# A change to a kernel

A Trainium2 kernel in raw Bass. Each change is traced through the code before it is run; then its result is given, and at the end why.

## The inputs

From the reference program:

~~~python
D_MODEL = 1024
BATCH = 1
SEQ = 512
DEPTH = 1
RET_HEADS = 4
RET_DK = 256
RET_DV = 512
RET_QK = RET_HEADS * RET_DK
RET_V = RET_HEADS * RET_DV
RET_CHUNK = 128
ROPE_BASE = 10000.0
LRU_WIDTH = 1536
LRU_BLOCKS = 8
LRU_BLOCK = LRU_WIDTH // LRU_BLOCKS
CONV_WIDTH = 4
LRU_C = 8.0
N_GROUPS = 4
EXPERTS_PER_GROUP = 8
N_EXPERTS = N_GROUPS * EXPERTS_PER_GROUP
TOP_K = 2
D_EXPERT = 512
MOE_ROWS = 128
IN_WIDTHS = (RET_QK, RET_QK, RET_V, RET_V, LRU_WIDTH, LRU_WIDTH, 2 * D_MODEL)
LN_EPS = 1e-5
DEEPNORM_ALPHA = (2.0 * DEPTH) ** 0.25
DEEPNORM_BETA = (8.0 * DEPTH) ** -0.25
kernel_name = 'hybrid_retention_rglru_hmoe_deepnorm'
~~~

The reference program's inputs, by name, type and shape:

~~~text
x: float32 [1, 512, 1024]
w_in: float32 [1, 1024, 11264]
b_merge: float32 [1, 2048]
conv_w: float32 [1, 4, 1536]
conv_b: float32 [1, 1536]
w_rg_r: float32 [1, 8, 192, 192]
b_rg_r: float32 [1, 1536]
w_rg_i: float32 [1, 8, 192, 192]
b_rg_i: float32 [1, 1536]
lru_lambda: float32 [1, 1536]
w_ret_o: float32 [1, 2048, 1024]
w_lru_o: float32 [1, 1536, 1024]
w_out: float32 [1, 1024, 1024]
ln1_g: float32 [1, 1024]
ln1_b: float32 [1, 1024]
w_group: float32 [1, 1024, 4]
b_group: float32 [1, 4]
w_exp_router: float32 [1, 1024, 32]
b_exp_router: float32 [1, 32]
w_e_gate: float32 [1, 32, 1024, 512]
w_e_up: float32 [1, 32, 1024, 512]
w_e_down: float32 [1, 32, 512, 1024]
ln2_g: float32 [1, 1024]
ln2_b: float32 [1, 1024]
~~~

## The kernel

This version passes the check below. Parts that the changes do not touch are left out, as marked.

~~~python
from contextlib import ExitStack
import numpy as np
import concourse.bass as bass
from concourse import mybir
F32 = mybir.dt.float32
F32R = mybir.dt.float32r
BF16 = mybir.dt.bfloat16
I32, U32 = mybir.dt.int32, mybir.dt.uint32
ALU = mybir.AluOpType
ACT = mybir.ActivationFunctionType
AX = mybir.AxisListType.X
ds = bass.ds
P = 128
TOKENS, D = 512, 1024
TT = TOKENS // P
# ... lines 16 to 19 left out
GROUPS, PER_GROUP, EXPERTS, FE = 4, 8, 32, 512
# ... lines 21 to 27 left out
ROWS = 64
BLOCKS = TOKENS // ROWS
MAX_OVERFLOW = (2 * TOKENS) // ROWS - 1
LIST_COLS = BLOCKS * EXPERTS
OVER = (BLOCKS - 1) * EXPERTS
NO_ROW = 4096
NEAR = 4
def by_rows(ap):
    return ap.rearrange("q (p b) -> q b p", b=NEAR)
def stored_rows(ap):
    return ap.rearrange("q (b p) -> q b p", b=NEAR)
V_CONV_W, V_CONV_B, V_BR, V_BI, V_LAM, V_MERGE, V_ROWS = 0, 48, 60, 72, 84, 96, 112
RING = 4
U_LRU = 0
U_GREC = U_LRU + 24
U_LO = U_GREC + 8
U_QK0 = U_LO + 16
U_HEAD = U_QK0 + 4
U_LAST = U_HEAD + 48
U_GRET = U_LAST + 8
U_RET3 = U_GRET + 8
U_OUT = U_RET3 + 4
U_END = U_OUT + 8
MRING = 21
M_END = 6 * EXPERTS
# ... lines 53 to 60 stand in the diff
        self.at = (base, i, per, ring)
        self.n = base + j + per * i
        self.j = j
        self.slot = (base + j) % ring
        self.fill = (base + j) // ring + (per // ring) * i + 1
    def ahead(self, d):
        base, i, per, ring = self.at
        return Unit(base, self.j + d, i, per, ring)
class Steps:
    def __init__(self, eng, sem):
        self.eng, self.sem, self.done, self.more = eng, sem, 0, 0
    def __call__(self, ins):
        ins.then_inc(self.sem, 1)
        self.done += 1
# ... lines 75 to 81 left out
def layer(nc, io, out):
    ctx = ExitStack()
    with ctx:
        BASE = 16896
        ctx.enter_context(nc.sbuf_tensor("fence", [P, 53000], F32))
        def at(name, kb, shape, dt=F32):
            return nc.alloc_sbuf_tensor_at(name, shape, dt, offset=BASE + int(kb * 1024))
        def sem(name):
            return ctx.enter_context(nc.semaphore(name))
        bank = ctx.enter_context(nc.psum_tensor("bank", [P, 8, 512], F32))
# ... lines 92 to 110 left out
        ret_hi, ret_lo = at("ret_hi", 112, [P, 4, TOKENS], F32R), at("ret_lo", 120, [P, 4, TOKENS], F32R)
        qk_hi, qk_lo = at("qk_hi", 128, [P, 4, TOKENS], F32R), at("qk_lo", 136, [P, 4, TOKENS], F32R)
        v_hi, v_lo = at("v_hi", 144, [P, TT, DV], F32R), at("v_lo", 152, [P, TT, DV], F32R)
        normed = at("normed", 160, [P, TT, DV])
        gated = at("gated", 168, [P, 4, TOKENS])
        rope = at("rope", 176, [P, 2, TOKENS])
        decay = at("decay", 180, [P, HEADS, TOKENS])
        rope_a, rope_b = at("rope_a", 188, [P, TOKENS]), at("rope_b", 190, [P, TOKENS])
        rope_o = at("rope_o", 192, [P, 4, TOKENS])
        g_ret = at("g_ret", 176, [P, KD, TOKENS])
        mrg = [at("mrg_01", 160, [P, 2, 2, KD, P], F32R), at("mrg_23", 80, [P, 2, 2, KD, P], F32R)]
        wo_hi = at("wo_hi", 0, [P, 2, KD, D // 2], F32R)
        wo_lo = [at("wo_lo0", 144, [P, KD, D // 2], F32R), at("wo_lo1", 128, [P, KD, D // 2], F32R)]
        ln1 = at("ln1", 32, [P, 2, D])
# ... lines 125 to 131 stand in the diff
        y_hi, y_lo = at("y_hi", 134, [P, D // 2], F32R), at("y_lo", 140, [P, D // 2], F32R)
        xg = at("xg", 136, [P, D])
        ht, ht_last = at("ht", 201, [P, FE // P, ROWS]), at("ht_last", 202, [P, FE // P, ROWS])
        iota_t = at("iota_t", 142, [P, TOKENS])
        pick_last = at("pick_last", 130, [P, TOKENS], F32R)
        y_hi_last, y_lo_last = at("y_hi_last", 136, [P, D // 2], F32R), at("y_lo_last", 138, [P, D // 2], F32R)
        lists_w = at("lists_w", 203, [P, LIST_COLS], I32)
        z_end = [bank[:, b:b + 2, :] for b in (2, 6, 0, 4)]
        bank_x = bank[:, 4, :].rearrange("p (k n) -> p k n", n=ROWS)
        bank_t = bank[:, 5, 0:FE // P * ROWS].rearrange("p (k n) -> p k n", n=ROWS)
        ln2 = at("ln2", 40, [P, 2, D])
        unused = at("unused", 144, [P, D])
        ident_r = at("ident_r", 148, [P, P], F32R)
        x2_hi, x2_lo = at("x2_hi", 0, [P, TT, D], F32R), at("x2_lo", 48, [P, TT, D], F32R)
# ... lines 146 to 162 left out
        first_x, first_t, first_w = small("first_x", EXPERTS, I32), small("first_t", EXPERTS), small("first_w", EXPERTS)
# ... lines 164 to 167 left out
        def rt(name, shape, dt=F32, size=4):
            t = at(name, rt_kb[0], [P, shape], dt)
            rt_kb[0] += (shape * size + 31) // 32 * 32 / 1024
# ... lines 171 to 178 left out
        ids = at("ids", 136, [P, 2 * TT, 2 * EXPERTS])
# ... lines 180 to 211 left out
        proj_ok, z_ok, x2_var, x2_std, x2_ok = (sem(n) for n in ("proj_ok", "z_ok", "x2_var", "x2_std", "x2_ok"))
# ... lines 213 to 220 left out
        m_loaded = [sem(f"m_loaded{k}") for k in range(MRING)]
        m_done = sem("m_done")
        xg_in, xe_turned, xe_ok = sem("xg_in"), sem("xe_turned"), sem("xe_ok")
        m_silu, h_ok, h_turned, ht_ok = sem("m_silu"), sem("h_ok"), sem("h_turned"), sem("ht_ok")
        pick_ok, yhi_ok, ylo_ok, z_made, z_added = sem("pick_ok"), sem("yhi_ok"), sem("ylo_ok"), sem("z_made"), sem("z_added")
        ovf_in, cur_w_ok, marks = sem("ovf_in"), sem("cur_w_ok"), sem("marks")
        pe_marks, x_idx_set = sem("pe_marks"), sem("x_idx_set")
        ln2_in = sem("ln2_in")
        f_mean, f_squares, f_std, f_ok, stored = (sem(n) for n in ("f_mean", "f_squares", "f_std", "f_ok", "stored"))
        eps_set, z_redone = sem("eps_set"), sem("z_redone")
        x2_hi_ok, x2_split = sem("x2_hi_ok"), sem("x2_split")
        w_in = io["w_in"][0].rearrange("(k p) n -> p k n", p=P)
        w_lru = io["w_lru_o"][0].rearrange("(k p) n -> p k n", p=P)
        w_ret = io["w_ret_o"][0].rearrange("(k p) n -> p k n", p=P)
# ... lines 235 to 241 stand in the diff
            return v.rearrange("a n -> (a n)").partition_broadcast(P)
        block = ctx.enter_context(nc.Block())
        @block.sync
        def _(sp):
            def load(u, dst_cols, src, k):
                sp.wait_ge(split_done, u.n + 1)
                dst = raw[:, u.slot, 0:dst_cols].rearrange("p (k n) -> p k n", k=k)
                sp.dma_start(dst, src).then_inc(loaded[u.slot], 16)
            def load_cols(u, col):
                load(u, 1024, w_in[:, :, ds(col, P)] if not isinstance(col, int) else w_in[:, :, col:col + P], KD)
            load_cols(Unit(U_LRU), OFF_U)
            for t in range(TT):
                if t == 2:
                    load_cols(Unit(U_LRU, 1), OFF_U + P)
                sp.dma_start(x_rows[:, t, :], x_view[t]).then_inc(x_in[t], 16)
            def load_gates(s):
                sp.wait_ge(rg_split, s + 1)
                for g, w in enumerate((io["w_rg_r"][0], io["w_rg_i"][0])):
                    a = w[ds(2 * s, 1)].rearrange("a i o -> (a i) o")
                    b = w[ds(2 * s + 1, 1)].rearrange("a i o -> (a i) o")
                    for rows, part, block in ((slice(0, P), 0, a[0:128]), (slice(0, 64), 2, a[128:192])):
                        for dst, src in [(0, slice(0, BLOCK))] if g == 0 else [(BLOCK, slice(P, BLOCK)), (BLOCK + 64, slice(0, P))]:
                            sp.dma_start(rg_raw[rows, part, dst:dst + src.stop - src.start], block[:, src]).then_inc(rg_in, 16)
                    for rows, part, block in ((slice(64, P), 2, b[0:64]), (slice(0, P), 1, b[64:192])):
                        for dst, src in [(BLOCK, slice(0, BLOCK))] if g == 0 else [(0, slice(64, BLOCK)), (P, slice(0, 64))]:
                            sp.dma_start(rg_raw[rows, part, dst:dst + src.stop - src.start], block[:, src]).then_inc(rg_in, 16)
# ... lines 268 to 282 left out
            with sp.Fori(0, 4) as i:
                for cc in range(2):
                    for part_k in range(2):
                        load(Unit(U_LO, 2 * cc + part_k, i, 4), 768, w_lru[:, 6 * part_k:6 * part_k + 6, ds(i * 256 + cc * P, P)], 6)
# ... lines 287 to 289 left out
            def load_vg(h, u):
                for j in range(4):
                    load(u.ahead(j), 1024, w_in[:, 2 * j:2 * j + 2, ds(h * DV + OFF_V, DV)] if not isinstance(h, int)
# ... lines 293 to 295 left out
            def load_ret(h, u):
                for j in range(4):
                    rows = w_ret[:, ds(4 * h, 4), 256 * j:256 * j + 256] if not isinstance(h, int) else w_ret[:, 4 * h:4 * h + 4, 256 * j:256 * j + 256]
                    load(u.ahead(j), 1024, rows, 4)
            sp.wait_ge(lru_split, WT + 3)
            sp.wait_ge(conv_split, WT)
            sp.dma_start(rope[:, :, :], io["rope"].rearrange("a p n -> p a n")).then_inc(tables_in, 16)
            sp.dma_start(decay[:, :, :], io["decay"].rearrange("h p n -> p h n")).then_inc(tables_in, 16)
            sp.wait_ge(rg_done, 24 + 6)
            w_rt_v = w_rt[:, :].rearrange("p (k n) -> p k n", k=KD)
            for a in range(KD // NEAR):
                ks, rows_a = slice(NEAR * a, NEAR * a + NEAR), slice(P * NEAR * a, P * NEAR * (a + 1))
                sp.dma_start(w_rt_v[:, ks, 0:GROUPS], io["w_group"][0][rows_a].rearrange("(p b) n -> p b n", b=NEAR)).then_inc(router_in, 16)
                sp.dma_start(w_rt_v[:, ks, GROUPS:36], io["w_exp_router"][0][rows_a].rearrange("(p b) n -> p b n", b=NEAR)).then_inc(router_in, 16)
            sp.dma_start(b_rt[:, 0:GROUPS], row(io["b_group"])).then_inc(router_in, 16)
            sp.dma_start(b_rt[:, GROUPS:36], row(io["b_exp_router"])).then_inc(router_in, 16)
# ... lines 312 to 318 left out
                load_cols(Unit(U_GRET, k), OFF_MERGE + P * k)
            load_ret(HEADS - 1, Unit(U_RET3))
            for k in range(KD):
                u = Unit(U_OUT, k)
                sp.wait_ge(split_done, u.n + 1)
                sp.dma_start(raw[:, u.slot, :], w_out[k]).then_inc(loaded[u.slot], 16)
            def load_x2(t):
                sp.wait_ge(units_done, U_RET3 + t + 1 + RING)
                sp.dma_start(x2[:, t, :], x_view[t]).then_inc(res_in, 16)
            for t in (0, 1):
                load_x2(t)
            sp.wait_ge(split_done, U_OUT + 6 + RING)
            sp.dma_start(ln1[:, 0, :], row(io["ln1_g"])).then_inc(ln1_in, 16)
            sp.wait_ge(qk_split, 4 * HEADS)
# ... lines 333 to 368 stand in the diff
            sp.wait_ge(ovf_ready, 1)
            n_over = sp.value_load(ovf_row[0:1, 32:33], min_val=0, max_val=MAX_OVERFLOW)
            with sp.If(n_over > 0):
                sp.wait_ge(scattered, 16 * 16)
                for half in (0, ROWS):
                    sp.dma_start(lists[half:half + ROWS, :], list_dram.rearrange("(p n) a -> p (n a)", p=ROWS)).then_inc(lists_in, 16)
                    sp.dma_start(lists_w[half:half + ROWS, :], list_w_dram.rearrange("(p n) a -> p (n a)", p=ROWS)).then_inc(lists_in, 16)
                with sp.Fori(0, MAX_OVERFLOW) as j:
                    with sp.If(n_over > j):
                        e = sp.value_load(ovf_row[0:1, ds(j + 16, 1)], min_val=0, max_val=EXPERTS - 1)
# ... lines 379 to 389 stand in the diff
                    sp.dma_start(out_view[t], x2[:, t, :]).then_inc(stored, 16)
                else:
                    for half in range(2):
                        sp.wait_ge(f_ok, 2 * t + half + 1)
                        cols = slice(512 * half, 512 * half + 512)
                        sp.dma_start(out_view[t][:, cols], x2[:, t, cols]).then_inc(stored, 16)
            sp.wait_ge(stored, 16 * (TT + 1))
        @block.gpsimd
        def _(pool):
            steps = Steps(pool, pool_steps)
            pool.memset(ident[:, :], 0.0).then_inc(ident_ok, 1)
            pool.wait_ge(ident_ok, 1)
            pool.affine_select(out=ident[:, :], in_=ident[:, :], compare_op=ALU.not_equal, fill=1.0, base=0,
                               pattern=[[-1, P]], channel_multiplier=1).then_inc(ident_ok, 1)
# ... lines 404 to 414 left out
            pool.wait_ge(proj_ok, 2 * TT)
# ... lines 416 to 418 left out
            pool.iota(over_c[:, :], pattern=[[1, OVER]], base=EXPERTS, channel_multiplier=0, allow_small_or_imprecise_dtypes=True)
# ... lines 420 to 436 left out
            for e in range(1, EXPERTS):
# ... lines 438 to 442 left out
            with pool.If(n_over > 0):
# ... lines 444 to 449 left out
                pool.wait_ge(z_made, 4 * LAST)
                with pool.Fori(0, MAX_OVERFLOW) as j:
                    with pool.If(n_over > j):
                        col = pool.value_load(ovf_row[0:1, ds(j, 1)], min_val=0, max_val=LIST_COLS - 1)
                        pool.wait_ge(xe_turned, j + EXPERTS)
                        pool.wait_ge(xg_in, 16 * j + 16 * (EXPERTS - 1))
                        pool.tensor_copy(x_idx[0:ROWS, :], lists[0:ROWS, ds(col, 1)]).then_inc(x_idx_set, 1)
# ... lines 457 to 460 left out
        def _(act):
            def copy(dst, src):
                return act.activation(dst, src, ACT.Copy)
# ... lines 464 to 474 left out
            for name, r, n in vectors:
                src = io[name][0]
                src = src.rearrange("k (t p) -> (k t) p", p=P) if name == "conv_w" else src.rearrange("(t p) -> t p", p=P)
                act.dma_start(vec_rows[r:r + n, :], src).then_inc(vec_in, 16)
# ... lines 479 to 487 left out
            def tail_gates(s, b):
                def gate(dst, g, j, x, where, first):
                    act.wait_ge(rg_done, 6 * s + where + 6)
                    bias = cur_v[dst:dst + x.shape[0], b, 5 + g, j:j + 1]
                    ins = act.activation((r_t, i_t)[g][dst:dst + x.shape[0], j, :], x, ACT.Sigmoid, bias=bias)
# ... lines 493 to 588 left out
            def act_vg(h, u):
# ... lines 590 to 602 left out
                for j in range(4):
                    split_hi(u.ahead(4 + j + 3))
                    done(u.ahead(4 + j))
                    act.activation(gated[:, j, :], bank[:, 4 + j, :], ACT.Silu).then_inc(silu_ok, 1)
# ... lines 607 to 665 left out
            def order_rows(dst, given):
                for a in range(KD // NEAR):
                    cols = slice(P * NEAR * a, P * NEAR * (a + 1))
                    last = copy(stored_rows(dst[:, cols]), by_rows(given[:, cols]))
                return last
            act.wait_ge(ln1_in, 32)
            order_rows(ln1[:, 1, :], ln1_b_in).then_inc(ln1_ordered, 1)
            for t in range(TT):
                if t:
                    x2t_out(t - 1)
                act.wait_ge(x2_var, t + 1)
                act.activation(scale_v[:, 0:1], mv[:, 1:2], ACT.Sqrt).then_inc(x2_std, 1)
            x2t_out(TT - 1)
            act.wait_ge(exp_ok, 1)
            act.activation(res[:, 8:28], res[:, 8:28], ACT.Exp).then_inc(exp_ok, 1)
            def xe_out(s):
                act.wait_ge(xe_turned, s + 1)
                copy(xe[:, :, :], bank_x[:, :, :]).then_inc(xe_ok, 1)
            def finished(n):
                act.wait_ge(m_done, n + 1)
# ... lines 686 to 693 stand in the diff
            def y_high(n, b, dst, w):
                finished(n + 1)
                act.activation(stored_rows(dst[:, :]), by_rows(bank[:, b, :]), ACT.Identity, scale=w).then_inc(yhi_ok, 1)
            act.wait_ge(picked, 1)
            for half in range(2):
                copy(rows_0[:, 256 * half:256 * half + 256], bank[:, 4, 256 * half:256 * half + 256]).then_inc(rows_ok, 1)
            act.wait_ge(xe_turned, 1)
            for half, ok in enumerate((xe_ok, xe_rest)):
                copy(xe[:, 4 * half:4 * half + 4, :], bank[:, 5, :].rearrange("p (k h n) -> p h k n", h=2, n=ROWS)[:, half, :, :]).then_inc(ok, 1)
            act.wait_ge(x2_stored, 16 * TT)
            for t in range(TT):
                act.activation(x2[:, t, :], x2[:, t, :], ACT.Copy, scale=ALPHA).then_inc(x2a_ok, 1)
            gate_rows(gu_unit(0), 0)
            xe_out(1)
            act.wait_ge(ovf_ready, 1)
            ht_out(0, ht)
            act.wait_ge(first_ready, 1)
            for e in range(LAST - 1):
                gate_rows(gu_unit(e + 1), e + 1)
                xe_out(e + 2)
                y_high(down_unit(e), 1, y_hi, first_w[:, e:e + 1])
                ht_out(e + 1, ht)
            def rows_high(t):
                finished(gu_unit(LAST - 1))
                act.wait_ge(z_added, 4 * (LAST - 2) + t + 1)
# ... lines 719 to 721 left out
            gate_rows(gu_unit(LAST), LAST)
            ht_out(LAST, ht_last)
            rows_high(2)
            y_high(down_unit(LAST - 1), 1, y_hi, first_w[:, LAST - 1:LAST])
            rows_high(3)
            y_high(down_unit(LAST), 4, y_hi_last, first_w[:, LAST:LAST + 1])
            act.wait_ge(ovf_ready, 1)
            n_over = act.value_load(ovf_row[0:1, 32:33], min_val=0, max_val=MAX_OVERFLOW)
            with act.If(n_over > 0):
                with act.Fori(0, MAX_OVERFLOW) as j:
                    with act.If(n_over > j):
                        xe_out(j + EXPERTS)
                        gate_rows(6 * j + M_END, j + EXPERTS)
                        ht_out(j + EXPERTS, ht)
                        act.wait_ge(cur_w_ok, 2 * j + 2)
                        y_high(6 * j + (M_END + 4), 1, y_hi, cur_w[:, 0:1])
# ... lines 738 to 740 left out
            for t in range(TT):
                mean, squares, std = (stats[:, 12 * t + x:12 * t + x + 1] for x in range(1, 4))
                scratch = unused[:, :].rearrange("q (c n) -> q c n", c=2)
                act.wait_ge(z_made, 4 * (LAST - 1) + t + 1)
# ... lines 745 to 751 left out
        def _(dve):
            step = Steps(dve, dve_steps)
            def tt(dst, a, b, op):
                return dve.tensor_tensor(dst, a, b, op)
# ... lines 756 to 788 left out
            tt(mag, lam, neg, ALU.max).then_inc(lam_e, 1)
# ... lines 790 to 794 left out
            step(tt(s, s, e, ALU.mult))
            step.wait()
            step(tt(s2, s, s, ALU.mult))
# ... lines 798 to 808 left out
            def gated_input(s, j):
                dve.wait_ge(gates_ok, 6 * s + 2 * j + 2 + 6)
                tt(i_t[:, j, :], i_t[:, j, :], conv[:, j, :], ALU.mult).then_inc(conv_read, 1)
            def tail(s, b, j):
# ... lines 813 to 818 left out
                step(tt(iv, iv, sq, ALU.mult))
# ... lines 820 to 823 left out
                tt(sq, sq, gelu_at(b, j), ALU.mult).then_inc(tail_ok, 1)
            def lru_parts(s):
# ... lines 826 to 828 left out
                for j in range(3):
                    k = 3 * s + j
                    at_k = slice(k, k + 1) if isinstance(k, int) else ds(k, 1)
# ... lines 832 to 844 left out
            def block_vectors(s, b):
                step(dve.tensor_scalar(cur_rate[:, 6 * b:6 * b + 3], rate[:, ds(3 * s, 3)], 1.0, None, ALU.mult))
                step(dve.tensor_scalar(cur_rate[:, 6 * b + 3:6 * b + 6], rate[:, ds(3 * s, 3)], -2.0, None, ALU.mult))
                step.wait()
                dve.tensor_scalar(cur_v[:, b, :, :], vec_k[:, :, ds(3 * s, 3)], 1.0, None, ALU.mult).then_inc(cur_ok, 1)
# ... lines 850 to 901 left out
            with dve.Fori(0, 4) as i:
                for cc in range(2):
# ... lines 904 to 906 left out
                    m = merge[:, ds(2 * i + cc, 1), :].rearrange("p a n -> p (a n)")
                    tt(m, m, bank[:, cc, :], ALU.mult).then_inc(lo_ok, 1)
            def rotate(h, a):
                cos, sin = rope[:, 0, :], rope[:, 1, :]
                for x, (f, g, op) in enumerate(((cos, sin, ALU.subtract), (sin, cos, ALU.add))):
                    if not (isinstance(h, int) and h == 0 and a + x == 0):
                        dve.wait_ge(roped, 4 * h + a + x)
                    step(tt(rope_a[:, :], bank[:, a, :], f, ALU.mult))
                    step(tt(rope_b[:, :], bank[:, a + 1, :], g, ALU.mult))
                    step.wait()
                    tt(rope_o[:, a + x, :], rope_a[:, :], rope_b[:, :], op).then_inc(roped, 1)
# ... lines 918 to 921 left out
            def ret_turned(h):
                for j in range(4):
                    dve.wait_ge(turned, 4 * h + j + 1 + 4)
                    tt(gated[:, j, :], bank[:, 4 + j, :], gated[:, j, :], ALU.mult).then_inc(retf_ok, 1)
# ... lines 926 to 946 left out
            def dve_vg(h, u):
# ... lines 948 to 952 left out
                d = decay[:, h, :] if isinstance(h, int) else decay[:, ds(h, 1), :].rearrange("p a n -> p (a n)")
# ... lines 954 to 957 left out
                for k, (a, b) in enumerate(spans):
                    dve.wait_ge(scored, 4 * h + k + 1 + 4)
                    tt(p_f[:, a:b], bank[:, k, 0:b - a], d[:, 0:b - a], ALU.mult).then_inc(masked_ok, 1)
                for k, (a, b) in enumerate(spans):
# ... lines 962 to 968 left out
            def moments(parts, var, std, rstd, n):
                for x, part_ap in enumerate(parts):
# ... lines 971 to 984 left out
            with dve.Fori(0, HEADS - 1) as h:
# ... lines 986 to 988 left out
                for j in range(4):
# ... lines 990 to 992 left out
                    for k in (2 * j, 2 * j + 1):
                        dve.wait_ge(ret_out, 8 * h + k + 1)
                        tt(acc[:, k, :], acc[:, k, :], bank[:, 4 + k % 4, :], ALU.add).then_inc(ret_out, 1)
# ... lines 996 to 1014 left out
            for j in range(4):
# ... lines 1016 to 1020 left out
                for k in pair:
                    dve.wait_ge(acc_ok, k + 1)
                    tt(g_ret[:, k, :], g_ret[:, k, :], bank[:, 4 + k % 4, :], ALU.mult).then_inc(ret_out, 1)
                for k in pair:
                    dve.wait_ge(ret_out, 8 * HEADS + k + 1)
                    tt(acc[:, k, :], acc[:, k, :], g_ret[:, k, :], ALU.add).then_inc(merged, 1)
# ... lines 1027 to 1057 left out
            for half in range(2):
                for t in range(TT):
                    n = TT * half + t + 1
                    dve.wait_ge(proj_ok, n)
# ... lines 1062 to 1065 left out
                    if half:
                        mid = bank[:, t - 1:t + 1, :] if t else bank[:, 6:8, :]
                        layer_norm(t, ln1, mid, by_rows, stored_rows, x2_var, x2_std, x2_ok)
            dve.wait_ge(router_in, 96)
            dve.wait_ge(consts_ok, 1)
            e_log = logit[:, 0:TT * EXPERTS].rearrange("p (t n) -> p t n", t=TT)
            g_log = logit[:, TT * EXPERTS:TT * 36].rearrange("p (t n) -> p t n", t=TT)
# ... lines 1073 to 1081 left out
            def wide(ap, n):
                return ap.unsqueeze(2).to_broadcast([P, ap.shape[1], n])
            def biased(dst, r, n0, n1):
                sums = bank[:, 6 if r is early else 1, 36 * r.start:36 * r.stop].rearrange("p (t n) -> p t n", n=36)
                step(tt(dst[:, r, :], sums[:, :, n0:n1], b_rt[:, n0:n1].unsqueeze(1).to_broadcast([P, many(r), n1 - n0]), ALU.add))
# ... lines 1087 to 1090 left out
            def is_best(r):
                step(tt(hg[:, r, :], g_log[:, r, :], wide(best_g[:, r], GROUPS), ALU.is_ge))
            def marked_ids(r):
                step(tt(hg[:, r, :], hg[:, r, :], group_ids(r), ALU.mult))
            def first_of_best(r):
                step(dve.tensor_reduce(red[:, r], hg[:, r, :], AX, ALU.min))
            def other_groups(r):
                step(tt(hg[:, r, :], group_ids(r), wide(red[:, r], GROUPS), ALU.not_equal))
            def mask(r):
                n = many(r) * GROUPS
                cols = slice(EXPERTS * r.start, EXPERTS * r.stop)
# ... lines 1102 to 1104 left out
            def group_exponents(r):
                step(tt(exps_t[:, r, :], g_log[:, r, :], wide(best_g[:, r], GROUPS), ALU.subtract))
            def best_two(r):
                for t in range(r.start, r.stop):
                    step(dve.max(best8[:, 8 * t:8 * t + 8], masked[:, EXPERTS * t:EXPERTS * t + EXPERTS]))
            def best_ids(r):
                for t in range(r.start, r.stop):
                    step(dve.max_index(idx8[:, 8 * t:8 * t + 8], best8[:, 8 * t:8 * t + 8], masked[:, EXPERTS * t:EXPERTS * t + EXPERTS]))
            def chosen(r):
                for k in range(2):
                    step(tt(mem[:, TT * k + r.start:TT * k + r.stop, :], iota_t[:, 0:EXPERTS].unsqueeze(1).to_broadcast([P, many(r), EXPERTS]),
                            wide(i3[:, k, r], EXPERTS), ALU.is_equal))
            def members(r):
                tt(mem_t[:, r, :], mem[:, r, :], mem[:, TT + r.start:TT + r.stop, :], ALU.add).then_inc(members_ok, 1)
            def places(r):
                step(dve.scalar_tensor_tensor(place[:, r], ranks[:, r, 0], 1.0, mem_t[:, r, 0], ALU.add, ALU.mult))
            def select(r):
                tt(sel[:, r, :], iota_t[:, 1:ROWS + 1].unsqueeze(1).to_broadcast([P, many(r), ROWS]),
# ... lines 1123 to 1171 left out
            tt(diff, b3[:, 1, :], b3[:, 0, :], ALU.subtract).then_inc(exp_ok, 1)
# ... lines 1173 to 1178 left out
            tt(ids[:, :, 0:EXPERTS], mem[:, :, :], per_pick(val_f[:, :], 32), ALU.mult).then_inc(ids_ok, 1)
# ... lines 1180 to 1186 left out
            step(tt(wts[:, TT:2 * TT], wts[:, 0:TT], diff, ALU.mult))
            step.wait()
            tt(ids[:, :, EXPERTS:2 * EXPERTS], mem[:, :, :], per_pick(wts[:, :], 32), ALU.mult).then_inc(ids_w_ok, 1)
# ... lines 1190 to 1196 left out
            for k in range(2):
                step(tt(prod[:, TT * k:TT * k + TT, :], mem[:, TT * k:TT * k + TT, :],
# ... lines 1199 to 1202 left out
            tt(hot_r[:, :, :], iota_r[:, :].unsqueeze(1).to_broadcast([P, 2 * TT, ROWS]), per_pick(af[:, 0:8], ROWS), ALU.is_equal).then_inc(hot_r_ok, 1)
            dve.wait_ge(first_built, 1)
            dve.tensor_scalar(first_x[0:ROWS, :], bank[0:ROWS, 3, 0:EXPERTS], float(NO_ROW), None, ALU.add).then_inc(first_idx, 1)
            step(dve.tensor_scalar(first_t[:, :], bank[:, 3, 0:EXPERTS], float(NO_ROW), None, ALU.add))
            dve.tensor_copy(first_w[:, :], bank[:, 3, EXPERTS:2 * EXPERTS]).then_inc(first_ready, 1)
            step(tt(prod[:, :, :], mem[:, :, :], exp_row.unsqueeze(1).to_broadcast([P, 2 * TT, 32]), ALU.mult))
# ... lines 1209 to 1211 left out
            rows_log, cols_log, exp_log = (n.bit_length() - 1 for n in (ROWS, LIST_COLS, EXPERTS))
# ... lines 1213 to 1218 left out
            step(tt(si, in_blk, blk, ALU.add))
            step.wait()
            dve.scalar_tensor_tensor(addr[:, :], af[:, 8:16], -float(EXPERTS), si, ALU.add, ALU.add).then_inc(addr_ok, 1)
# ... lines 1222 to 1225 left out
            step(dve.memset(over_s[:, :], 0.0))
            step.wait()
            step(dve.tensor_tensor_scan(over_r[:, :], over[:, :], over_s[:, :], 0.0, ALU.add, ALU.add))
            step.wait()
            step(dve.tensor_copy(ovf_row[:, 32:33], over_r[:, OVER - 1:OVER]))
            step(tt(over_s[:, :], over_r[:, :], over[:, :], ALU.subtract))
            step.wait()
            step(dve.scalar_tensor_tensor(over_s[:, :], over_s[:, :], part[:, :], over[:, :], ALU.is_equal, ALU.mult))
            step.wait()
            step(tt(over_s[:, :], over_s[:, :], over_c[:, :], ALU.mult))
            step.wait()
            dve.tensor_reduce(ovf_col[:, :], over_s[:, :], AX, ALU.add).then_inc(ovf_ok, 1)
            def build_pick(dst, t_col):
# ... lines 1239 to 1246 stand in the diff
            step.wait()
            dve.tensor_scalar(ovf_row[0:1, 16:32], ovf_row[0:1, 0:16], EXPERTS - 1, None, ALU.bitwise_and).then_inc(ovf_ready, 1)
            def y_low(s, b, dst, high, w):
                dve.wait_ge(yhi_ok, s + 1)
                dve.scalar_tensor_tensor(stored_rows(dst[:, :]), by_rows(bank[:, b, :]), w, stored_rows(high[:, :].bitcast(F32)),
                                         ALU.mult, ALU.subtract).then_inc(ylo_ok, 1)
            def add_z(a, first=False, tiles=range(TT)):
                for t in tiles:
                    dve.wait_ge(z_made, a + (t + 1))
                    if not first:
                        dve.wait_ge(z_added, a + (t - 3))
                    z = x2[:, t, :].rearrange("p (b n) -> p b n", b=2)
                    tt(z, z, bank[:, 2:4, :] if t % 2 == 0 else bank[:, 6:8, :], ALU.add).then_inc(z_added, 1)
            dve.wait_ge(x2a_ok, TT)
            def rows_low(t):
                dve.wait_ge(x2_hi_ok, t + 1)
                dve.wait_ge(z_added, 4 * (LAST - 2) + t + 1)
                sub(x2_lo[:, t, :], x2[:, t, :], x2_hi[:, t, :]).then_inc(x2_split, 1)
            for e in range(LAST):
                if e:
                    add_z(4 * (e - 1), e == 1, (0, 1))
                if e == LAST - 1:
                    dve.wait_ge(m_done, gu_unit(LAST - 1) + 2)
# ... lines 1270 to 1277 left out
                if e == LAST - 1:
                    rows_low(2)
                y_low(e, 1, y_lo, y_hi, first_w[:, e:e + 1])
            dve.wait_ge(h_turned, LAST + 1)
            build_pick(pick_last, first_t[:, LAST:LAST + 1])
            rows_low(3)
            y_low(LAST, 4, y_lo_last, y_hi_last, first_w[:, LAST:LAST + 1])
            dve.memset(mv[:, 0:1], EPS).then_inc(eps_set, 1)
            n_over = dve.value_load(ovf_row[0:1, 32:33], min_val=0, max_val=MAX_OVERFLOW)
            with dve.If(n_over > 0):
                dve.wait_ge(lists_in, 64)
                for t in range(TT):
                    dve.wait_ge(z_made, 4 * (LAST - 1) + t + 1)
                    dve.tensor_copy(x2[:, t, :].rearrange("p (b n) -> p b n", b=2), z_end[t]).then_inc(z_added, 1)
                with dve.Fori(0, MAX_OVERFLOW) as j:
                    with dve.If(n_over > j):
                        col = dve.value_load(ovf_row[0:1, ds(j, 1)], min_val=0, max_val=LIST_COLS - 1)
                        dve.tensor_copy(cur_t[:, :], lists[:, ds(col, 1)]).then_inc(cur_w_ok, 1)
                        dve.tensor_copy(cur_w[:, :], lists_w[:, ds(col, 1)].bitcast(F32)).then_inc(cur_w_ok, 1)
                        dve.wait_ge(cur_w_ok, 2 * j + 2)
                        build_pick(pick, cur_t[:, 0:1])
                        gate_up_rows(j + EXPERTS)
                        y_low(j + EXPERTS, 1, y_lo, y_hi, cur_w[:, 0:1])
                        add_z(4 * j + 4 * LAST)
                dve.wait_ge(z_redone, TT)
            dve.wait_ge(ln2_in, 32)
            for t in range(TT):
# ... lines 1305 to 1307 left out
                for c_, cols in enumerate(halves):
                    step(dve.scalar_tensor_tensor(x2[:, t, cols].rearrange("q (p b) -> q p b", b=NEAR), z_end[t][:, c_, :].rearrange("q (b p) -> q p b", b=NEAR),
                                                  mean, ln2[:, 0, cols].rearrange("q (p b) -> q p b", b=NEAR), ALU.add, ALU.mult))
# ... lines 1311 to 1316 left out
        def _(pe):
            def products(dst, pairs, first=True, last=True):
                n = len(pairs)
                for x, (sh, sl, mh, ml) in enumerate(pairs):
# ... lines 1321 to 1371 left out
            def rg_tiles(s):
# ... lines 1373 to 1382 left out
                def half_rows(banks, w_of):
                    for x, (w, c_) in enumerate(((rg_hi, conv_hi), (rg_hi, conv_lo), (rg_lo, conv_hi))):
                        for block, b in enumerate(banks):
# ... lines 1386 to 1417 left out
            for k in range(KD):
                if k < 2:
                    pe.wait_ge(gelu_ok, 12 + 3)
                elif k < 4:
# ... lines 1422 to 1526 left out
            def project(half, t, ks):
# ... lines 1528 to 1534 left out
                if ks[-1] == KD - 1:
                    last.then_inc(proj_ok, 1)
# ... lines 1537 to 1582 left out
            def lists_part(js):
                for j in js:
                    for side in (0, ROWS):
                        last = pe.matmul(bank[side:side + ROWS, 3, 0:2 * EXPERTS], hot_r[:, j, :], ids[:, j, :], start=j == 0, stop=j == 2 * TT - 1)
                return last
            pe.wait_ge(z_ok, 2 * TT)
            pe.wait_ge(ids_ok, 1)
            pe.wait_ge(hot_r_ok, 1)
            pe.wait_ge(ids_w_ok, 1)
            lists_part(range(3))
            for k in range(NEAR):
                pe.wait_ge(rows_ok, 1 + k // 2)
                last = pe.transpose(bank[:, 5, P * k:P * k + P], rows_0[:, P * k:P * k + P], ident[:, :])
            last.then_inc(xe_turned, 1)
            lists_part(range(3, 2 * TT)).then_inc(first_built, 1)
            def turn_x(s):
                pe.wait_ge(xg_in, 16 * s)
                pe.wait_ge(xe_ok, s)
                pe.sem_inc(pe_marks, 1)
                for k in range(KD):
# ... lines 1603 to 1609 stand in the diff
                        last = pe.matmul(bank[side:side + ROWS, 0, :], xe[:, 4 * half + k, :], w[:, FE * k:FE * k + FE],
                                         start=half == 0 and k == 0, stop=half == 1 and k == 3)
                        if k == 3:
                            last.then_inc(m_done, 1)
            def gate_up(e, half):
                if half == 0:
                    pe.wait_ge(xe_ok, e + 1)
                    if e:
                        pe.wait_ge(h_ok, e)
                elif isinstance(e, int) and e == 0:
                    pe.wait_ge(xe_rest, 1)
                n = gu_unit(e) + 2 * half
                loaded_m(n)
                loaded_m(n + 1)
                gate_up_half(half, m_raw[n % MRING], m_raw[(n + 1) % MRING])
            def turn_h(s):
                pe.wait_ge(h_ok, s + 1)
# ... lines 1627 to 1629 left out
                for k in range(FE // P):
                    last = pe.transpose(bank_t[:, k, :], h_rows[0:ROWS, P * k:P * k + P], ident[0:ROWS, 0:ROWS])
                last.then_inc(h_turned, 1)
            def down_half(half, h, b, w):
                for k in range(2):
                    for c_ in range(2):
                        last = pe.matmul(bank[ROWS * c_:ROWS * c_ + ROWS, b, :], h[:, 2 * half + k, :],
                                         w[:, D * k + 512 * c_:D * k + 512 * c_ + 512],
                                         start=half == 0 and k == 0, stop=half == 1 and k == 1)
                last.then_inc(m_done, 1)
            def down(e, h, b, halves=range(2)):
                pe.wait_ge(ht_ok, e + 1)
                if e and b == 1:
                    pe.wait_ge(ylo_ok, e)
                for half in halves:
                    n = down_unit(e) + half
                    loaded_m(n)
                    down_half(half, h, b, m_raw[n % MRING])
            def combine(a, tiles, sources, first=False):
                for t in tiles:
                    if not (first and t < 2):
                        pe.wait_ge(z_added, a + (t - 1))
                    for x, (choose, high, low) in enumerate(sources):
                        for y in (high, low):
                            for b in range(2):
                                side = ROWS * b
                                last = pe.matmul(bank[:, (2 if t % 2 == 0 else 6) + b, :], choose[side:side + ROWS, P * t:P * t + P],
                                                 y[side:side + ROWS, :], start=x == 0 and y is high,
                                                 stop=x == len(sources) - 1 and y is low)
                    last.then_inc(z_made, 1)
            def combine_next(e, tiles):
                pe.wait_ge(ylo_ok, e + 1)
                pe.wait_ge(pick_ok, e + 1)
                combine(4 * e, tiles, [(pick, y_hi, y_lo)], e == 0)
            for half in range(2):
# ... lines 1665 to 1669 left out
            for e in range(LAST):
# ... lines 1671 to 1679 left out
                if e + 2 < EXPERTS:
                    turn_x(e + 2)
                down(e, ht, 1, (0,))
                if e == LAST - 1:
                    turn_h(e + 1)
                down(e, ht, 1, (1,))
                if e < LAST - 1:
                    turn_h(e + 1)
            down(LAST, ht_last, 4)
# ... lines 1689 to 1701 left out
            pe.wait_ge(z_added, 4 * (LAST - 1))
            pe.wait_ge(ylo_ok, LAST)
            pe.wait_ge(pick_ok, LAST + 1)
            for t in range(TT):
                if t == 2:
                    pe.wait_ge(h_ok, LAST + 1)
                if t == 3:
                    pe.wait_ge(ht_ok, LAST + 1)
                rows_so_far(t)
                finish_rows(t, False, pick, y_hi, y_lo)
                if t == 0:
                    pe.wait_ge(ylo_ok, LAST + 1)
                finish_rows(t, True, pick_last, y_hi_last, y_lo_last).then_inc(z_made, 1)
            pe.wait_ge(ovf_ready, 1)
            n_over = pe.value_load(ovf_row[0:1, 32:33], min_val=0, max_val=MAX_OVERFLOW)
            with pe.If(n_over > 0):
                pe.wait_ge(z_added, 4 * LAST)
                with pe.Fori(0, MAX_OVERFLOW) as j:
                    with pe.If(n_over > j):
                        s = j + EXPERTS
                        turn_x(s)
                        pe.wait_ge(xe_ok, s + 1)
                        pe.wait_ge(h_ok, s)
                        pe.wait_ge(ovf_in, 96 * j + 96)
                        for half in range(2):
                            gate_up_half(half, m_raw[2 * half], m_raw[2 * half + 1])
                        turn_h(s)
# ... lines 1729 to 1735 stand in the diff
                        pe.wait_ge(z_added, 4 * j + (4 * LAST + 4))
                for t in range(TT):
                    for b in range(2):
                        last = pe.matmul(z_end[t][:, b, :], ident[:, :], x2[:, t, 512 * b:512 * b + 512], start=True, stop=True)
                    last.then_inc(z_redone, 1)
_INS = ['x', 'w_in', 'b_merge', 'conv_w', 'conv_b', 'w_rg_r', 'b_rg_r', 'w_rg_i', 'b_rg_i', 'lru_lambda', 'w_ret_o',
        'w_lru_o', 'w_out', 'ln1_g', 'ln1_b', 'w_group', 'b_group', 'w_exp_router', 'b_exp_router', 'w_e_gate',
        'w_e_up', 'w_e_down', 'ln2_g', 'ln2_b']
def _tables():
    half = DK // 2
    inv = np.float32(10000.0) ** (-np.arange(half, dtype=np.float32) / np.float32(half))
    ang = np.arange(TOKENS, dtype=np.float32)[None, :] * inv[:, None]
    rope = np.stack([np.cos(ang), np.sin(ang)]).astype(np.float32)
# ... lines 1749 to 1752 left out
def kernel(**inputs):
# ... lines 1754 to 1756 left out
    arrays, io = {}, {}
# ... lines 1758 to 1760 left out
    for name, value in given.items():
        a = np.ascontiguousarray(value)
        arrays[f"in_{name}_dram"] = a
        io[name] = nc.dram_tensor(f"in_{name}_dram", a.shape, mybir.dt.from_np(a.dtype), kind="ExternalInput").ap()
    out = nc.dram_tensor("out_0_dram", (1, TOKENS, D), F32, kind="ExternalOutput").ap()
    layer(nc, io, out)
    r = _run(nc, [arrays], core_ids=[0])
    return r.results[0]["out_0_dram"]
~~~

## The check

Each version is built for the chip and then run in the instruction-level simulator with its race detector on. The run must end, and the outputs must be finite and agree with the reference within bounds. A version can fail by a data race, a semaphore race, a deadlock, NaN or inf, wrong values, a read of memory that it has not written, or a refusal by the build. The simulator fills memory that was never written with NaN and refuses most reads of bytes that still belong to an earlier tile.

## Change 1, to the kernel above

~~~diff
--- before.py
+++ after.py
@@ -53,8 +53,16 @@
 LAST = EXPERTS - 1
 def gu_unit(e):
     return 6 * e - 2 if e else 0
+M_KB = (112, 120, 96, 104, 40, 176, 184, 0, 48, 56, 8, 144, 152, 80, 160, 168, 88, 16, 24, 32, 192)
+FIRST_ROUND = (0, 1, 2, 3, 4, 5, 6, 8, 9, 7, 10, 11, 12, 14, 15, 13, 16, 17, 18, 19, 20)
+def joined(n):
+    return n % MRING < MRING - 1 and M_KB[n % MRING + 1] == M_KB[n % MRING] + 8
 def down_unit(e):
     return 6 * e + (8 if e < LAST else 4)
+def second_of_pair(n):
+    return any(n == down_unit(e) + 1 and joined(down_unit(e)) for e in range(EXPERTS))
+def loads_into(n):
+    return sum(1 for k in range(n % MRING, n + 1, MRING) if not second_of_pair(k))
 class Unit:
     def __init__(self, base, j=0, i=0, per=0, ring=RING):
         assert per % ring == 0
@@ -125,7 +133,8 @@
         x2 = at("x2", 64, [P, TT, D])
         x2_t = at("x2_t", 192, [P, 2, D])
         ln1_b_in = at("ln1_b_in", 196, [P, D])
-        m_raw = [at(f"m_raw{n}", kb, [P, 2048]) for n, kb in enumerate((112, 120, 96, 104, 176, 184, 40, 48, 56, 0, 8, 144, 152, 160, 168, 80, 88, 16, 24, 32, 192))]
+        m_raw = [at(f"m_raw{n}", kb, [P, 2048]) for n, kb in enumerate(M_KB)]
+        m_pair = {n: at(f"m_pair{n}", M_KB[n], [P, 4096]) for n in range(MRING - 1) if joined(n)}
         xe = at("xe", 128, [P, KD, ROWS])
         h_rows = at("h_rows", 130, [P, FE])
         pick = at("pick", 132, [P, TOKENS], F32R)
@@ -235,7 +244,7 @@
         w_out = io["w_out"][0].rearrange("(k p) n -> k p n", p=P)
         w_gate = io["w_e_gate"][0].rearrange("e (a p b) n -> p e a (b n)", p=P, b=NEAR)
         w_up = io["w_e_up"][0].rearrange("e (a p b) n -> p e a (b n)", p=P, b=NEAR)
-        w_down = io["w_e_down"][0].rearrange("e (h p b) n -> p e h (b n)", p=P, b=2)
+        w_down = io["w_e_down"][0].rearrange("e (p b) n -> p e (b n)", p=P, b=NEAR)
         x_view = io["x"][0].rearrange("(t p) d -> t p d", p=P)
         out_view = out[0].rearrange("(t p) d -> t p d", p=P)
         def row(v):
@@ -333,36 +342,45 @@
             sp.dma_start(ln1_b_in[:, :], row(io["ln1_b"])).then_inc(ln1_in, 16)
             for t in (2, 3):
                 load_x2(t)
-            def load_m(n, src):
-                if n == 2:
+            def slot_free(n):
+                if n >= MRING:
+                    return sp.wait_ge(m_done, n + 1 - MRING)
+                if n in (2, 3, 5, 6):
                     sp.wait_ge(mrg_split, KD)
-                if n == 6:
+                if n in (4, 8, 9):
                     sp.wait_ge(split_done, U_END + RING)
-                if n == 9:
+                if n in (7, 10, 11, 12, 17, 18):
                     sp.wait_ge(proj_ok, TT)
-                if 13 <= n < 17:
-                    sp.wait_ge(proj_ok, TT + n - 12)
+                if n in (14, 15):
+                    sp.wait_ge(proj_ok, TT + 2)
+                if n in (13, 16):
+                    sp.wait_ge(proj_ok, TT + 3 + (n - 13) // 3)
                 if n == 19:
                     sp.wait_ge(x2_ok, TT + 1)
                 if n == 20:
                     sp.wait_ge(routed, TT)
-                if n >= MRING:
-                    sp.wait_ge(m_done, n + 1 - MRING)
-                sp.dma_start(m_raw[n % MRING][:, :].rearrange("p (k n) -> p k n", k=src.shape[1]), src).then_inc(m_loaded[n % MRING], 16)
-            def expert(w, e, k0, k1):
-                return w[:, ds(e, 1), k0:k1, :].rearrange("p e k n -> p (e k) n")
-            def load_gate_up(e):
-                for half in range(2):
-                    load_m(gu_unit(e) + 2 * half, expert(w_gate, e, half, half + 1))
-                    load_m(gu_unit(e) + 2 * half + 1, expert(w_up, e, half, half + 1))
-            def load_down(e):
-                for half in range(2):
-                    load_m(down_unit(e) + half, expert(w_down, e, half, half + 1))
-            load_gate_up(0)
-            for e in range(LAST):
-                load_gate_up(e + 1)
-                load_down(e)
-            load_down(LAST)
+            def expert(w, e, half):
+                return w[:, ds(e, 1), half:half + 1, :].rearrange("p e k n -> p (e k n)")
+            def expert_down(e, c0, c1):
+                return w_down[:, ds(e, 1), c0:c1].rearrange("p e n -> p (e n)")
+            def load_unit(n):
+                slot_free(n)
+                e = (n + 2) // 6 if n < M_END - 2 else EXPERTS
+                down = [x for x in (e - 1, e - 2) if 0 <= x < EXPERTS and down_unit(x) <= n < down_unit(x) + 2]
+                if down:
+                    half = n - down_unit(down[0])
+                    if half == 0 and joined(n):
+                        slot_free(n + 1)
+                        sp.dma_start(m_pair[n % MRING][:, :], expert_down(down[0], 0, 4096)).then_inc(m_loaded[n % MRING], 16)
+                    elif not second_of_pair(n):
+                        sp.dma_start(m_raw[n % MRING][:, :], expert_down(down[0], 2048 * half, 2048 * half + 2048)).then_inc(m_loaded[n % MRING], 16)
+                    return
+                x = n - gu_unit(e)
+                sp.dma_start(m_raw[n % MRING][:, :], expert((w_gate, w_up)[x % 2], e, x // 2)).then_inc(m_loaded[n % MRING], 16)
+            for n in FIRST_ROUND:
+                load_unit(n)
+            for n in range(MRING, M_END):
+                load_unit(n)
             sp.wait_ge(m_done, M_END - MRING + 4)
             sp.dma_start(ln2[:, 0, :], row(io["ln2_g"])).then_inc(ln2_in, 16)
             sp.dma_start(ln2[:, 1, :], row(io["ln2_b"])).then_inc(ln2_in, 16)
@@ -379,11 +397,9 @@
                         sp.wait_ge(m_done, 6 * j + M_END)
                         for half in range(2):
                             for x, w in enumerate((w_gate, w_up)):
-                                sp.dma_start(m_raw[2 * half + x][:, :].rearrange("p (k n) -> p k n", k=1),
-                                             expert(w, e, half, half + 1)).then_inc(ovf_in, 16)
+                                sp.dma_start(m_raw[2 * half + x][:, :], expert(w, e, half)).then_inc(ovf_in, 16)
                         for half in range(2):
-                            sp.dma_start(m_raw[4 + half][:, :].rearrange("p (k n) -> p k n", k=1),
-                                         expert(w_down, e, half, half + 1)).then_inc(ovf_in, 16)
+                            sp.dma_start(m_raw[5 + half][:, :], expert_down(e, 2048 * half, 2048 * half + 2048)).then_inc(ovf_in, 16)
             for t in range(TT):
                 if t < TT - 1:
                     sp.wait_ge(f_ok, 2 * t + 2)
@@ -686,8 +702,7 @@
             def gate_rows(n, s):
                 finished(n + 3)
                 act.wait_ge(h_turned, s)
-                act.activation(h_rows[0:ROWS, :].rearrange("q (h b p) -> q h b p", b=2, p=P),
-                               bank[0:ROWS, 0, :].rearrange("q (h p b) -> q h b p", b=2, p=P), ACT.Silu).then_inc(m_silu, 1)
+                act.activation(stored_rows(h_rows[0:ROWS, :]), by_rows(bank[0:ROWS, 0, :]), ACT.Silu).then_inc(m_silu, 1)
             def ht_out(s, dst):
                 act.wait_ge(h_turned, s + 1)
                 copy(dst[:, :, :], bank_t[:, :, :]).then_inc(ht_ok, 1)
@@ -1239,8 +1254,8 @@
                 dve.tensor_scalar(dst[:, :], iota_t[:, :], t_col, None, ALU.is_equal).then_inc(pick_ok, 1)
             def gate_up_rows(s):
                 dve.wait_ge(m_silu, s + 1)
-                rows = h_rows[0:ROWS, :].rearrange("q (h b p) -> q h b p", b=2, p=P)
-                tt(rows, bank[ROWS:P, 0, :].rearrange("q (h p b) -> q h b p", b=2, p=P), rows, ALU.mult).then_inc(h_ok, 1)
+                rows = stored_rows(h_rows[0:ROWS, :])
+                tt(rows, by_rows(bank[ROWS:P, 0, :]), rows, ALU.mult).then_inc(h_ok, 1)
             gate_up_rows(0)
             dve.wait_ge(ovf_turned, 1)
             step(dve.tensor_copy(ovf_row[0:1, 0:16], bank[0:1, 7, 256:272]))
@@ -1603,7 +1618,9 @@
                     last = pe.transpose(bank_x[:, k, :], xg[0:ROWS, P * k:P * k + P], ident[0:ROWS, 0:ROWS])
                 last.then_inc(xe_turned, 1)
             def loaded_m(n):
-                pe.wait_ge(m_loaded[n % MRING], 16 * (n // MRING + 1))
+                if second_of_pair(n):
+                    n -= 1
+                pe.wait_ge(m_loaded[n % MRING], 16 * loads_into(n))
             def gate_up_half(half, gate, up):
                 for k in range(4):
                     for side, w in ((0, gate), (ROWS, up)):
@@ -1729,7 +1746,7 @@
                         pe.wait_ge(ht_ok, s + 1)
                         pe.wait_ge(ylo_ok, s)
                         for half in range(2):
-                            down_half(half, ht, 1, m_raw[4 + half])
+                            down_half(half, ht, 1, m_raw[5 + half])
                         pe.wait_ge(ylo_ok, s + 1)
                         pe.wait_ge(pick_ok, s + 1)
                         combine(4 * j + 4 * LAST, range(TT), [(pick, y_hi, y_lo)])
~~~

### Trace

1. The hunks in order.
- `M_KB`, `FIRST_ROUND`, `joined`, `second_of_pair`, `loads_into`: new ring addresses, issue order and load counts.
- `m_raw` moves to `M_KB`; new tensors `m_pair{n}`, [P, 4096] fp32, each over two `m_raw` slots.
- `w_down`: partition p now holds rows 4p+b.
- Sync queue: `load_m` becomes `slot_free` and `load_unit`; touches `m_loaded`, `m_done`, `mrg_split`, `split_done`, `proj_ok`, `x2_ok`, `routed`.
- Overflow loads: down weights go to `m_raw[5]`, `m_raw[6]`.
- `gate_rows` and `gate_up_rows`: new column order of `h_rows` from bank 0.
- `loaded_m`: new target on `m_loaded`.
- Overflow `down_half` reads `m_raw[5 + half]`.

2. Units and pairs. Gate/up of expert 0 is units 0–3, expert 1 is 4–7, `down_unit(0)` is 8–9, expert 2 is 10–13, `down_unit(1)` is 14–15. The slots `down_unit(e) % 21` run 8, 14, 20, 5, 11, 17, 2 and repeat. Addresses: 48/56, 160/168, 192 (last slot, not joined), 176/184, 144/152, 16/24, 96/104. `down_unit(30)` = 188 is slot 20, not joined. `down_unit(31)` = 190 is slot 1: 120 then 96, not joined.

3. Does `load_unit` choose the right source? n=8: e=1, `down` = [0], half 0, joined, one DMA into `m_pair[8]`. n=9: second of a pair, no DMA. n=10: e=2, no down match, x=0, gate half 0. n=20, 21: e=3, expert 2, separate halves into slots 20 and 0. n=184: e=31, x=0. n=190, 191: e=32, expert 31, separate halves. Every unit maps as `gu_unit` and `down_unit` expect.

4. First-round waits, by address.
- 96, 104, 176, 184 (slots 2, 3, 5, 6): `mrg_split` ≥ 8.
- 40, 48, 56 (slots 4, 8, 9): `split_done` ≥ `U_END + RING`.
- 0, 8, 144, 152 (slots 7, 10, 11, 12): `proj_ok` ≥ 4, the first half of `wo_hi` and `wo_lo0`.
- 160, 168 (`mrg_01`): `proj_ok` ≥ 6, for both since the pair spans 16 KiB.
- 80 and 88 (`mrg_23`): 7 and 8.
- 32 and 192: `x2_ok` ≥ 5 and `routed` ≥ 4.
Are 16 and 24, the second half of `wo_hi`, freed too early by `proj_ok` ≥ 4 at n=17, 18? `FIRST_ROUND` puts 16 before 17, and unit 16 holds the sync sequencer at `TT + 3 + 1` = 8. The Trainium skill, "DMA: Bandwidth & Descriptors", places such waits on the issuing sequencer before dispatch, so 17 and 18 leave after all eight projections. The removed `load_m` waits each have a counterpart at the same address.

5. Can the reordered issue hang? Units 8 and 14 go ahead of 7 and 13. Their waits name semaphores of the projection phase; the projection lines are partly left out, and the printed `loaded_m` calls all come after `z_ok` ≥ 8. From n=21 a pair waits for `m_done` ≥ n−19, which depends only on units issued earlier. No cycle forms in the printed lines.

6. Ring reuse and counts. n=26 (pair 5/6): waits `m_done` ≥ 6, then ≥ 7, which covers the readers of units 5 and 6. `loads_into(26)` counts 5 and 26: target 32. n=27 is redirected to 26. Slot 9: unit 9 has no DMA, unit 30 is the first, `loads_into(30)` = 1, target 16. Slot 8: 8, 29, 50 give 16, 32, 48. Last: slot 2 at n=191 has units 2, 23, 44, …, 191, none a second of a joined pair (190 is not joined), ten loads, target 160. Each new load into a slot follows `m_done` of the slot's previous unit, so one DMA per semaphore is in flight and each wait has one way of being met.

7. Late tenants of ring bytes. `ln2` at 40 is now slot 4, last unit 172; the load waits `m_done` ≥ 175. The overflow loads use slots 0–3, 5, 6 and so skip 40. `x2_hi` at 0–16 covers slots 7 and 10, last units 175 and 178; `rows_high` starts with `finished(gu_unit(LAST - 1))`, that is `m_done` ≥ 179. `x2_lo` at 48–64 covers units 176 and 177; `rows_low` waits on `x2_hi_ok`, whose increment is in left-out lines of `rows_high`, below that wait. 144–152 is slot 11, last unit 179, and the vector engine waits for 180. The remap keeps each last reader under its wait.

8. Values. Bank 0 column f = 4p+b is moved by `by_rows`/`stored_rows` to `h_rows` column 128b+p, in both the Silu and the product. Transpose k puts f = 4p+k on partition p of `ht[:, k, :]`. `expert_down(e, 0, 4096)` holds row 4p+b at columns 1024b onward. `down_half` pairs `h[:, 2*half + k, :]` with `w[:, D*k ...]` of the slot holding columns 2048·half onward, so b = 2·half+k. The bytes match. Operands stay fp32, with one PSUM input per vector instruction, and the DMAs are uncast 128-partition copies from the sync queue. `m_pair` takes no new space.

9. Who writes the bytes that `down` reads, and under which name? The write for expert 0 is `sp.dma_start(m_pair[n % MRING][:, :], ...)`, tensor `m_pair8`, bytes 48–64 KiB. The read is `down_half(half, h, b, m_raw[n % MRING])`, which the diff leaves alone: tensor `m_raw8` for n=8 and `m_raw9` for n=9. Has `m_raw8` been written by then? Unit 8 is the first use of slot 8, and the first DMA under the name `m_raw8` is unit 29, which waits for `m_done` ≥ 9, after this very read. No printed line reads `m_pair` at all. `loaded_m(8)` orders the read after the DMA, so this is no race; the bytes are complete but belong to `m_pair8`, a separately allocated tensor. The simulator refuses most reads of bytes that still belong to an earlier tile, and this read is of that kind. The same holds for experts 1, 3, 4, 5, 6 and onward; for expert 3, `m_raw5` was written at unit 5 but `m_pair5` overwrote it at unit 26.

10. Weighing. Steps 3 to 8 show no race, hang or wrong arithmetic. The one finding is step 9, and it does not depend on timing or routing: the first matmul of `down(0, ht, 1, (0,))` takes its moving operand from `m_raw8`, never written under that name. It comes before any overflow path or output. The Trainium skill does not say how ownership of aliased raw tensors is tracked; if only addresses counted, the version would give right values. By the check's stated rule on ownership, the forecast is a refused read at that matmul.

Verdict before the run: it reads memory that it has not written, or goes out of bounds (chance of passing: 24 in 100).

### Result

The version read memory that it had not written, or went out of bounds.

~~~text
RuntimeError: Attempt to read data for sbuf tensor m_raw8_107 (id: 65) accessed memory that's potentially conflicting with
  - m_pair8_123 (line 96, 
~~~

## Trying a fix

Step 9 found it: `m_raw8_107` is the operand of `down(0, ht, 1, (0,))`, and `m_pair8_123` the owner left by unit 8's joined load; the message is cut after line 96. Every joined slot shares the slip, so the repair gives both names one allocation, leaving loads, waits and readers alone.

~~~diff
--- before.py
+++ after.py
@@ -134,6 +134,7 @@
         x2_t = at("x2_t", 192, [P, 2, D])
         ln1_b_in = at("ln1_b_in", 196, [P, D])
-        m_raw = [at(f"m_raw{n}", kb, [P, 2048]) for n, kb in enumerate(M_KB)]
-        m_pair = {n: at(f"m_pair{n}", M_KB[n], [P, 4096]) for n in range(MRING - 1) if joined(n)}
+        m_pair = {n: at(f"m_pair{n}", M_KB[n], [P, 4096]) for n in range(MRING - 1) if joined(n) and not joined(n - 1)}
+        m_raw = [m_pair[n][:, 0:2048] if n in m_pair else m_pair[n - 1][:, 2048:4096] if n - 1 in m_pair else at(f"m_raw{n}", kb, [P, 2048])
+                 for n, kb in enumerate(M_KB)]
         xe = at("xe", 128, [P, KD, ROWS])
         h_rows = at("h_rows", 130, [P, FE])
~~~

Joined loads, single loads and matmuls now name one tensor, so the bytes read belong to the tensor read. Slots 17, 18 and 19 are contiguous; slot 18 becomes the second half of `m_pair[17]`, and slot 19 stays alone. Addresses, space and counts do not change. Remaining risks are a left-out use needing a tensor handle where a view now stands, and a later fault hidden until now; both look modest. Chance of passing: 82 in 100.

The patched version passed the check.

The run confirms that one tensor per joined pair ends the refusal; the patched version was not run on a chip. Addresses, loads and waits are unchanged, so only the check is quieted, and nothing of the change is given up. "Every joined slot shares the slip" is false: `joined(0)` holds, yet slot 0 starts no paired load. Overflow loads use separate `m_raw` slots and need no mending.

## Why change 1 failed

The rule comes from the check and the message: most reads, this one among them, of bytes last written under another tensor's name are refused. Before the change, `load_m` wrote the same `m_raw[n % MRING]` that `down` reads.

By the code only the checker objects: `at` gives both tensors one offset, and `loaded_m(8)` waits for the full 16, which the Trainium skill, "DMA: Bandwidth & Descriptors", equates with all data landed (chip not run).

The trace in hindsight. Step 9 decided it. Its "and onward" is too wide: experts 9, 16, 23 and 30 start on slot 20, as expert 2 does, and expert 31 on slot 1, so their halves are loaded separately under the `m_raw` names. The result settles step 10's doubt: the simulator's refusal went by tensor, not by address alone.

Step 6 says that "each wait has one way of being met". That holds for the count of 16, but the step passes over a further increment: unit 29 is released by unit 8's `m_done`, so it can raise `m_loaded[8]` before `loaded_m(9)` waits there for 16. This is safe, because that increment is ordered after the paired load's 16, already awaited in `loaded_m(8)`.

Step 5 rested on left-out projection lines and left-out `gate_up` calls; step 7 on the unprinted `x2_hi_ok` increment and on what follows the wait for 180. The patched version keeps those waits and passed in the simulator, which settles nothing about the chip. The trace named no second fault; the same mismatch for experts 1, 3, 4, 5, 6 (not reached in the failing run) falls under the same patch.

To carry over. When a change adds a tensor over the addresses of existing ones, follow every reader of those bytes and check that it reads through the tensor that last wrote them, or a view of it; here the simulator refused the old name although bytes and waits were right.
